# A change to a kernel

A Trainium2 kernel in raw Bass. Each change is traced through the code before it is run; then its result is given, and at the end why.

## The inputs

From the reference program:

~~~python
D_MODEL = 1024
BATCH = 1
SEQ = 256
DEPTH = 2
N_META = 16
N_EVEN = (DEPTH + 1) // 2
N_ODD = DEPTH // 2
EPS = 1e-5
D_SSD = D_MODEL // 2
SSD_HEADDIM = 64
SSD_HEADS = D_SSD // SSD_HEADDIM
SSD_GROUPS = 2
SSD_STATE = 128
SSD_CONV = 5
SSD_CHUNK = 128
SSD_CONV_DIM = D_SSD + 2 * SSD_GROUPS * SSD_STATE
D_DIFF = D_MODEL // 2
DIFF_HEADDIM = 64
DIFF_HEADS = D_DIFF // (2 * DIFF_HEADDIM)
ROPE_THETA = 500000.0
ROPE_DIM = DIFF_HEADDIM // 4
Q_BLOCK = 128
IN_AB = D_SSD + SSD_CONV_DIM + 2 * SSD_HEADS + 3 * D_DIFF
D_HYENA = D_MODEL
HYENA_SHORT = 3
HYENA_BANDS = 16
HYENA_EMB = 2 * HYENA_BANDS + 1
HYENA_FILTER_WIDTH = 64
HYENA_SHIFT = 0.05
HYENA_TARGET = 1e-2
HYENA_FAST_DECAY = 0.3
HYENA_SLOW_DECAY = 1.5
D_FF = 2816
N_EXPERTS = 8
TOP_K = 2
D_FF_EXPERT = 3584
kernel_name = 'hybrid_ssd_diffattn_hyena_moe_encoder'
F32 = jnp.float32
~~~

The reference program's inputs, by name, type and shape:

~~~text
x: float32 [1, 256, 1024]
meta_tokens: float32 [16, 1024]
norm_mix_even: float32 [1, 1024]
w_in_ab: float32 [1, 1024, 3088]
ssd_conv_w: float32 [1, 5, 1024]
ssd_conv_b: float32 [1, 1024]
ssd_a_log: float32 [1, 2, 8]
ssd_dt_bias: float32 [1, 2, 8]
ssd_d: float32 [1, 2, 8]
ssd_norm_w: float32 [1, 512]
diff_lambda: float32 [1, 4, 64]
diff_subln_w: float32 [1, 128]
w_out_ab: float32 [1, 1024, 1024]
norm_ffn_even: float32 [1, 1024]
ffn_w_gate: float32 [1, 1024, 2816]
ffn_w_up: float32 [1, 1024, 2816]
ffn_w_down: float32 [1, 2816, 1024]
norm_mix_odd: float32 [1, 1024]
hy_w_in: float32 [1, 1024, 3072]
hy_b_in: float32 [1, 3072]
hy_conv_w: float32 [1, 3, 3072]
hy_conv_b: float32 [1, 3072]
hy_f_w1: float32 [1, 33, 64]
hy_f_b1: float32 [1, 64]
hy_f_w2: float32 [1, 64, 64]
hy_f_b2: float32 [1, 64]
hy_f_w3: float32 [1, 64, 64]
hy_f_b3: float32 [1, 64]
hy_f_w4: float32 [1, 64, 2048]
hy_f_freq: float32 [1, 3, 64]
hy_skip: float32 [1, 1024]
hy_w_out: float32 [1, 1024, 1024]
hy_b_out: float32 [1, 1024]
norm_ffn_odd: float32 [1, 1024]
moe_router: float32 [1, 1024, 8]
moe_w_gate: float32 [1, 8, 1024, 3584]
moe_w_up: float32 [1, 8, 1024, 3584]
moe_w_down: float32 [1, 8, 3584, 1024]
final_norm: float32 [1024]
~~~

## The kernel

This version passes the check below. Parts that the changes do not touch are left out, as marked.

~~~python
from contextlib import ExitStack
import math
import numpy as np
# ... lines 4 to 9 stand in the diff
ACT = mybir.ActivationFunctionType
AX = mybir.AxisListType
P = 128
D = 1024
KT = D // P
SEQ = 256
META = 16
T = SEQ + META
# ... lines 18 to 22 left out
FF = 2816
FFT = FF // P
FEXP = 3584
NE = 8
HY = 3 * D
# ... lines 28 to 36 stand in the diff
ROUND = 12582912.0
C_NME, C_CW, C_CB, C_SNW, C_SUB, C_NFE, C_NMO, C_BIN, C_SKIP, C_BOUT, C_A = 0, 8, 48, 56, 60, 61, 69, 77, 101, 109, 117
# ... lines 39 to 45 stand in the diff
    K_AT[_name] = (_at, _n)
    _at += _n
K_ALL = _at
K_FIRST = K_AT["uf"][0]
def shape_constants():
    f32 = np.float32
    c = np.zeros((P, K_ALL), f32)
    def put(name, a):
        at, n = K_AT[name]
        c[:a.shape[0], at:at + n] = a.reshape(a.shape[0], n)
# ... lines 56 to 63 left out
    pos = np.arange(T, dtype=f32)
# ... lines 65 to 79 left out
    put("cf", tiles(np.cos(w).astype(f32)))
    put("sf", tiles(np.sin(w).astype(f32)))
    put("ci", tiles((np.cos(w[META:]).T / T).astype(f32)))
    put("si", tiles((np.sin(w[META:]).T / T).astype(f32)))
    us = (np.arange(SEQ)[:, None] < np.arange(SEQ)[None, :]).astype(f32)
# ... lines 85 to 92 stand in the diff
    ang = (f32(2.0 * math.pi) * pos / f32(T))[:, None] * bands[None, :]
    zpos = np.ascontiguousarray(np.concatenate([t[:, None], np.cos(ang), -np.sin(ang)], axis=-1).T.astype(f32))
    lo, hi = math.log(1e-2) / 1.5, math.log(1e-2) / 0.3
    deltas = np.abs(np.linspace(lo, hi, D, dtype=f32))
    window = (np.exp(-t[:, None] * deltas[None, :]) + f32(0.05)).astype(f32)
    return {"k_table": c, "k_sel8": sel8, "k_zpos": zpos, "k_window": np.ascontiguousarray(tiles(window))}
class Steps:
    def __init__(self, eng, chain):
        self.eng, self.chain, self.count, self.i, self.per = eng, chain, {}, None, {}
    def __call__(self, ins, sem=None):
        sem = self.chain if sem is None else sem
        ins.then_inc(sem, 1)
        n = self.count[id(sem)] = self.count.get(id(sem), 0) + 1
        self.eng.wait_ge(sem, n if self.i is None or id(sem) not in self.per else self.per[id(sem)] * self.i + n)
    def credit(self, sem, n):
        self.count[id(sem)] = self.count.get(id(sem), 0) + n
    def loop(self, i, per):
        self.i, self.per = i, {id(s): k for s, k in per}
        self.start = dict(self.count)
    def end(self, times):
        for s, k in self.per.items():
            assert self.count.get(s, 0) - self.start.get(s, 0) == k, (self.count.get(s, 0), self.start.get(s, 0), k)
            self.count[s] = self.start.get(s, 0) + k * times
        self.i = None
def tile_order():
    order = []
    def add(group, first, n=1):
        order.extend((group, k) for k in range(first, first + n))
# ... lines 121 to 158 left out
    add("vspec", 0, 12)
    add("inv", 0, 8)
    add("ho", 0, 8)
    add("ss4", 0)
# ... lines 163 to 169 stand in the diff
CREDIT = {"hy": 8, "gate": 4, "up": 4}
def trunk(nc, A, out):
    ctx = ExitStack()
    with ctx:
        sems = {}
        def sem(name):
            if name not in sems:
                sems[name] = ctx.enter_context(nc.semaphore(name))
            return sems[name]
        def sb(name, shape, dt=F32):
            return ctx.enter_context(nc.sbuf_tensor(name, shape, dt))
        ps = [ctx.enter_context(nc.psum_tensor(f"ps{i}", [P, 512], F32)) for i in range(8)]
        hT = sb("hT", [P, KT, T])
# ... lines 183 to 191 left out
        eps = sb("eps", [P, 1])
        bcast = sb("bcast", [P, 16 + 16 + 256 + 16 + 4])
        lam = sb("lam", [P, 8])
        wdt = sb("wdt", [P, KT, 16])
# ... lines 196 to 204 stand in the diff
            return a.rearrange("p (a b) -> p a b", a=dims[0]) if dims else a
# ... lines 206 to 212 stand in the diff
            n = a * (b or 1) * (c or 1)
            assert at + n <= arena_n, (at, n)
            v = arena[:, at:at + n]
            if c:
                return v.rearrange("p (a b c) -> p a b c", a=a, b=b)
            return v.rearrange("p (a b) -> p a b", a=a) if b else v
# ... lines 219 to 245 left out
        KR = area(0, 3, D)
        KI = area(3072, 3, D)
        kfb = area(6144, 3, 2 * D)
        KE = area(12288, 3, D)
        KO = area(15360, 3, D)
# ... lines 251 to 254 left out
        pad = area(12672, 8, T + 2)
        vtok = area(14864, 3, D)
        YR = area(17936, 3, D)
        YI = area(21008, 3, D)
# ... lines 259 to 279 stand in the diff
            return ps[n % 8]
        def used(group):
            return sem("used_" + group)
        block = ctx.enter_context(nc.Block())
# ... lines 284 to 317 left out
        slot_in = [sem(f"slot{i}_in") for i in range(RING)]
        def slot(n, k=KT):
            return ring[:, n % RING, 0:k * 256].rearrange("p (k n) -> p k n", k=k)
        moe = {n: A[n] for n in ("moe_w_gate", "moe_w_up", "moe_w_down")}
        @block.sync
        def _(sp):
            for n, (src, k) in enumerate(stream):
                if n >= RING:
                    sp.wait_ge(sem("tile_ready"), NUMBER[last_tile(n - RING)] + 1)
                if n == B_FF + 8:
                    sp.dma_start(win, A["k_window"]).then_inc(sem("window_in"), 16)
# ... lines 329 to 354 stand in the diff
            for tt in range(2):
                sp.wait_ge(sem("out_ready"), 2 * tt + 2)
                sp.dma_start(out[0, tt * P:(tt + 1) * P, :], osb2[:, tt, :]).then_inc(sem("out_done"), 16)
            sp.wait_ge(sem("out_done"), 32)
        @block.gpsimd
        def _(pool):
            g = Steps(pool, sem("pool_chain"))
            g(nc.gpsimd.memset(ones[:], 1.0), sem("pool_consts"))
            g(nc.gpsimd.memset(eps[:], EPS), sem("pool_consts"))
            g(nc.gpsimd.memset(zero16[:], 0.0), sem("pool_consts"))
# ... lines 365 to 372 left out
            for k in range(6):
# ... lines 374 to 376 left out
                g(nc.gpsimd.tensor_tensor(YR[0:n, k // 2, c], prod[0:n, 0, :], prod[0:n, 1, :], ALU.subtract), sem("spec_ready"))
                g(nc.gpsimd.tensor_tensor(YI[0:n, k // 2, c], prod[0:n, 2, :], prod[0:n, 3, :], ALU.add), sem("spec_ready"))
        @block.scalar
        def _(act):
            a = Steps(act, sem("act_chain"))
            act.dma_start(ktab[:, 0:K_FIRST], A["k_table"][:, 0:K_FIRST]).then_inc(sem("ident_in"), 16)
            act.dma_start(xtok, A["x"][0].rearrange("(t p) d -> p t d", p=P)).then_inc(sem("x_in"), 16)
            act.dma_start(mtok[0:META, :], A["meta_tokens"]).then_inc(sem("x_in"), 16)
# ... lines 385 to 402 left out
            for which, at, src in rows:
                act.dma_start(prow[at:at + src.shape[0], which, :], src).then_inc(sem("param_in"), 16)
# ... lines 405 to 412 left out
            act.dma_start(d_in, A["ssd_d"].rearrange("e a h -> e (a h)").partition_broadcast(P)).then_inc(sem("dt_in"), 16)
# ... lines 414 to 420 left out
            def copy(group, k, dst, part=P, cols=slice(0, T), scale=1.0):
                t = ready(act, group, k)
                a(nc.scalar.activation(dst, t[0:part, cols], ACT.Copy, scale=scale), used(group))
# ... lines 424 to 426 left out
            def square(lo, hi, toks=slice(0, T)):
                a(nc.scalar.activation(sq[:, lo:hi, toks], hT[:, lo:hi, toks], ACT.Square), sem("act_squares"))
# ... lines 429 to 550 left out
            a(nc.scalar.activation(kfb[0:META, 2, :], kfb[0:META, 2, :], ACT.Abs), sem("kabs_ready"))
            for k in range(12):
                ft, half = k // 4, k % 2
                n = TOKS[ft][1]
                dst = KR if k % 4 < 2 else KI
# ... lines 556 to 561 left out
            with act.Fori(0, 3) as i:
                a.loop(i, [(used("hy"), 8), (sem("tap0_ready"), 8)])
                for b in range(8):
# ... lines 565 to 570 left out
                    a(nc.scalar.activation(hyc[:, bass.ds(j, 1), :].rearrange("p a t -> p (a t)"), pad[:, b, 0:T], ACT.Identity,
                                           bias=par[:, bass.ds(j + C_HCB, 1)], scale=par[:, bass.ds(j + C_HCW, 1)]), sem("tap0_ready"))
                a.end(3)
            for k in range(6):
                tt, half = k // 2, k % 2
# ... lines 576 to 578 left out
            square(0, 4, slice(META, T))
            t = ready(act, "ss4", 0)
            a(nc.scalar.activation(rstd[:, 0:SEQ], t[:, 0:SEQ], ACT.Sqrt, bias=eps[:, 0:1], scale=1.0 / D), used("ss4"))
            act.wait_ge(sem("logit_shift"), 1)
# ... lines 583 to 614 stand in the diff
        def _(dve):
            v = Steps(dve, sem("dve_chain"))
            V = nc.vector
            def mult_add(out_, in0, scalar, in1, s=None, op0=ALU.mult, op1=ALU.add):
                v(V.scalar_tensor_tensor(out=out_, in0=in0, scalar=scalar, in1=in1, op0=op0, op1=op1), s)
# ... lines 620 to 628 left out
            V.memset(crd[:, 0:1], 0.0).then_inc(used("up"), CREDIT["up"])
            V.memset(crd[:, 1:2], 0.0).then_inc(sem("taps_ready"), 8)
# ... lines 631 to 638 left out
            v(V.tensor_reduce(lam[:, 1:2], lam_in[:, 128:192], AX.X, ALU.add), sem("lam_sums"))
# ... lines 640 to 643 left out
            for j in range(8):
# ... lines 645 to 650 left out
                for k in range(1, CONV):
                    mult_add(c, xp[:, j, k:k + T], w(k), c, sem("conv_ready") if k == CONV - 1 else None)
# ... lines 653 to 656 left out
            mult_add(dtw[:, 1, :], dtw[:, 0, :], -1.0, dtw[:, 0, :], sem("dt_raw"), ALU.mult, ALU.max)
            dve.wait_ge(sem("dt_log"), 1)
            mult_add(dtw[:, 4, :], dtw[:, 0, :], 0.0, dtw[:, 3, :], sem("dt_ready"), ALU.max, ALU.add)
            for tt in range(3):
                mult_add(dtw[:, 5, 16 * tt:16 * tt + 16], dtw[:, 4, 16 * tt:16 * tt + 16], -1.0, dtw[:, 7, 0:16], sem("a_vec_ready"), ALU.mult, ALU.mult)
# ... lines 662 to 666 left out
            for h in range(HEADS):
# ... lines 668 to 673 left out
                v(V.tensor_tensor(m[0:META, 2, :], m[0:META, 2, :], RB[0:META, h % 2, 2, :], ALU.add), sem("decay_sum"))
# ... lines 675 to 681 left out
                v(V.tensor_tensor(m[0:META, 2, :], m[0:META, 2, :], wt[0:META, 2, :], ALU.mult), sem("m_ready"))
# ... lines 683 to 691 left out
            for g in range(2):
                dve.wait_ge(used("gss"), g + 1)
                v(V.reciprocal(sq[:, 4 + g, :], sq[:, 4 + g, :]))
                for k in range(2 * g, 2 * g + 2):
                    mult_add(cat[:, k, :], ysb[:, k, :], par[:, C_SNW + k:C_SNW + k + 1], sq[:, 4 + g, :], sem("cat_ready"), ALU.mult, ALU.mult)
# ... lines 697 to 728 left out
            for k in range(4):
                dve.wait_ge(used("oss"), k + 1)
                v(V.reciprocal(sq[:, 4 + k, :], sq[:, 4 + k, :]))
                mult_add(cat[:, 4 + k, :], osb[:, k, :], lam[:, 5:6], sq[:, 4 + k, :], sem("cat_ready"), ALU.mult, ALU.mult)
# ... lines 733 to 738 left out
            V.memset(crd[:, 2:3], 0.0).then_inc(used("gate"), CREDIT["gate"])
# ... lines 740 to 755 left out
                v(V.tensor_tensor(hT[:, j, :], hT[:, j, :], t[:, 0:T], ALU.add), used("down"))
# ... lines 757 to 773 left out
            for pp, ts in ((P, slice(0, 2)), (META, slice(2, 3))):
                v(V.tensor_tensor(KE[0:pp, ts, :], kfb[0:pp, ts, 0:D], kfb[0:pp, ts, D:2 * D], ALU.add))
                v(V.tensor_tensor(KO[0:pp, ts, :], kfb[0:pp, ts, 0:D], kfb[0:pp, ts, D:2 * D], ALU.subtract), sem("keo_ready"))
            dve.wait_ge(sem("kabs_ready"), 1)
            for pp, ts in ((P, slice(0, 2)), (META, slice(2, 3))):
                v(V.tensor_tensor(kfb[0:pp, ts, 0:D], kfb[0:pp, ts, 0:D], kfb[0:pp, ts, D:2 * D], ALU.add), sem("kabs_sum"))
# ... lines 780 to 784 left out
            V.memset(crd[:, 4:5], 0.0).then_inc(used("hy"), CREDIT["hy"])
            v.credit(sem("taps_ready"), 8)
            with dve.Fori(0, 3) as i:
                v.loop(i, [(sem("taps_ready"), 8), (sem("dve_chain"), 8)])
                for b in range(8):
# ... lines 790 to 793 left out
                    mult_add(o, pad[:, b, 2:2 + T], par[:, bass.ds(j + C_HCW + 48, 1)], o, sem("taps_ready"))
                v.end(3)
            v(V.tensor_tensor(hyc[:, 8:16, :], hyc[:, 8:16, :], hyc[:, 0:8, :], ALU.mult), sem("v_ready"))
            for k in range(6):
                ft, half = k // 2, k % 2
# ... lines 799 to 807 left out
                v(V.tensor_tensor(prod[0:n, 2, :], KR[0:n, ft, c], ti[0:n, :], ALU.mult), sem("prod_ready"))
            for j in range(8):
                t = ready(dve, "inv", j)
                v(V.tensor_scalar(ytmp[:, 0, :], hyc[:, 8 + j, META:T], par[:, C_SKIP + j:C_SKIP + j + 1], None, ALU.mult))
# ... lines 812 to 827 stand in the diff
            for tt in range(2):
                l = lg[:, NE * tt:NE * tt + NE]
                l_f = l.rearrange("p (a f) -> p a f", a=1).to_broadcast([P, NE, NE])
                l_e = l.rearrange("p (e a) -> p e a", a=1).to_broadcast([P, NE, NE])
# ... lines 832 to 834 left out
                v(V.tensor_scalar(sh[:, NE * tt:NE * tt + NE], l, m1[:, tt:tt + 1], None, ALU.subtract), sem("logit_shift") if tt == 1 else None)
# ... lines 836 to 840 left out
            v(V.tensor_scalar(pick, rank, 1.5, None, ALU.is_lt), sem("pick_ready"))
            dve.wait_ge(sem("gate_exp"), 1)
            v(V.tensor_tensor(ex, ex, pick, ALU.mult))
            for tt in range(2):
# ... lines 845 to 917 stand in the diff
            f = Steps(dve, sem("final_chain"))
            f(V.reciprocal(rstd[:, 0:SEQ], rstd[:, 0:SEQ]))
            for k in range(KT):
                f(V.scalar_tensor_tensor(out=xn[:, k, 0:SEQ], in0=hT[:, k, META:T], scalar=par[:, C_FIN + k:C_FIN + k + 1],
                                         in1=rstd[:, 0:SEQ], op0=ALU.mult, op1=ALU.mult), sem("final_xn"))
            for k in range(4):
                dve.wait_ge(sem("final_turn"), k + 1)
                f(V.tensor_copy(osb2[:, k // 2, 512 * (k % 2):512 * (k % 2) + 512], ps[1 + k][:, :]), sem("out_ready"))
        @block.tensor
        def _(pe):
            def open_tile(group, k):
                n = NUMBER[(group, k)]
                if n >= 8:
                    g, j = ORDER[n - 8]
                    if g == "vspec":
                        pe.wait_ge(sem("prod_ready"), 2 * j + 2)
                    else:
                        pe.wait_ge(used(g), j + 1 + CREDIT.get(g, 0))
                return ps[n % 8]
            def close(ins):
                ins.then_inc(sem("tile_ready"), 1)
            def mm(o, l, r, start=True, stop=True):
                return nc.tensor.matmul(o, l, r, start=start, stop=stop)
            def turn(o, src, n=P):
                return nc.tensor.transpose(o, src, ident[0:n, 0:n])
            def arrived(n):
                pe.wait_ge(slot_in[n % RING], 16 * (n // RING + 1))
# ... lines 945 to 1056 left out
                    o = open_tile("at", 3 * h + kt)
# ... lines 1058 to 1100 left out
                        o2 = [open_tile("down", 2 * b + j) for j in range(2)]
# ... lines 1102 to 1122 left out
            for k in range(12):
                f0, nf = TOKS[k // 4]
                table, src = (CF, KE) if k % 4 < 2 else (SF, KO)
# ... lines 1126 to 1143 left out
            with pe.Fori(0, 3) as i:
                for b in range(4):
                    n = B_HY + b
                    pe.wait_ge(slot_in[n % RING], 16 * (n // RING + 1) + 16 * i)
# ... lines 1148 to 1162 left out
            for k in range(12):
                f0, nf = TOKS[k // 4]
                half = k // 2 % 2
# ... lines 1166 to 1195 left out
            o = open_tile("pos", 0)
            pick = rt[:, 64:80]
            for tt in range(2):
                for st in range(2):
                    mm(o[:, NE * tt:NE * tt + NE], US[:, st, P * tt:P * tt + P], pick[:, NE * st:NE * st + NE], st == 0, st == 1)
# ... lines 1201 to 1277 stand in the diff
            last.then_inc(sem("final_ss"), 1)
            pe.wait_ge(sem("final_xn"), KT)
            for k in range(4):
                for c in range(4):
# ... lines 1282 to 1303 left out
~~~

## The check

Each version is built for the chip and then run in the instruction-level simulator with its race detector on. The run must end, and the outputs must be finite and agree with the reference within bounds. A version can fail by a data race, a semaphore race, a deadlock, NaN or inf, wrong values, a read of memory that it has not written, or a refusal by the build. The simulator fills memory that was never written with NaN and refuses most reads of bytes that still belong to an earlier tile. The race detector takes semaphore waits and drains, with what follows from them, as order. Queue order serves between TensorE's matmuls and transposes, except in the row-tile case below; on another engine it does not order a compute instruction's write after an earlier compute instruction's read, whatever the distance. It also counts as data races, when nothing orders them, two engines on one PSUM bank and 32-partition quadrant, reads included; two matmuls from different row tiles of one tiling mode into one bank and quadrant; and two Pool instructions in which different Q7 cores both read or both write the same 16 partitions, the cores being counted from each operand's start partition. A wait on an engine's compute instruction covers its earlier compute instructions. Most reads of SBUF or PSUM bytes last written under another tensor's name are refused, padding included.

## Change 1, to the kernel above

~~~diff
--- before.py
+++ after.py
@@ -4,6 +4,7 @@
 import concourse.bass as bass
 from concourse import mybir
 F32 = mybir.dt.float32
+F32R = mybir.dt.float32r
 BF16 = mybir.dt.bfloat16
 I32 = mybir.dt.int32
 ALU = mybir.AluOpType
@@ -28,9 +29,10 @@
 SHORT = 3
 RING = 4
 SLOT = 11 * 256
-CAP = 96
+CAP = 128
 STAGES = FEXP // 256
-ITEMS = 2 * NE
+LATER = 2 * SEQ // (CAP + 1)
+ITEMS = NE + LATER
 LAMBDA_INIT = 0.8 - 0.6 * math.exp(-0.3 * 0)
 TWO_PI_A = 6.28125
 TWO_PI_B = 2.0 * math.pi - TWO_PI_A
@@ -39,7 +41,8 @@
 C_HCW, C_HCB, C_NFO, C_FIN, C_B = 128, 200, 224, 232, 240
 C_FV = 256
 K_SIZES = [("ident", P), ("perm", P), ("cos", T), ("sin", T), ("uf", 3 * T), ("ub", 3 * T), ("cf", 3 * T), ("sf", 3 * T),
-           ("ci", 3 * SEQ), ("si", 3 * SEQ), ("us", 2 * SEQ), ("iota", CAP), ("tri", NE * NE), ("cand", 2 * ITEMS)]
+           ("ci", 3 * SEQ), ("si", 3 * SEQ), ("us", 2 * SEQ), ("iota", CAP), ("tri", NE * NE),
+           ("nth", LATER * NE), ("expert", LATER * NE)]
 K_AT = {}
 _at = 0
 for _name, _n in K_SIZES:
@@ -85,8 +88,8 @@
     put("us", us.reshape(2, P, SEQ).transpose(1, 0, 2))
     put("iota", np.tile(np.arange(CAP, dtype=f32), (P, 1)))
     put("tri", np.tile((np.arange(NE)[:, None] > np.arange(NE)[None, :]).astype(f32).reshape(1, -1), (P, 1)))
-    cand = np.stack([np.tile(np.arange(NE), 2), np.repeat([CAP, 2 * CAP], NE)]).astype(f32)
-    put("cand", np.tile(cand.reshape(1, -1), (P, 1)))
+    put("nth", np.tile(np.repeat(np.arange(LATER), NE).astype(f32), (P, 1)))
+    put("expert", np.tile(np.tile(np.arange(NE), LATER).astype(f32), (P, 1)))
     sel8 = np.repeat(np.eye(HEADS, dtype=f32), P, axis=1)
     t = pos / f32(T - 1)
     bands = np.linspace(1e-4, 15, 16, dtype=f32)
@@ -163,7 +166,6 @@
     add("logit", 0)
     add("xk", 0, 4)
     add("pos", 0)
-    add("gt", 0, 4)
     return order
 ORDER = tile_order()
 NUMBER = {key: n for n, key in enumerate(ORDER)}
@@ -196,9 +198,31 @@
         fw1 = sb("fw1", [33, 64])
         fw23 = sb("fw23", [64, 2, 64])
         router = sb("router", [P, KT, NE])
-        ring = sb("ring", [P, RING, SLOT])
+        crd = sb("crd", [P, 16])
+        zero16 = sb("zero16", [P, 512], BF16)
+        tabf = sb("tabf", [1, 16])
+        tab = sb("tab", [1, 16], I32)
         arena_n = 25344
-        arena = sb("arena", [P, arena_n])
+        with ExitStack() as early:
+            arena = early.enter_context(nc.sbuf_tensor("arena", [P, arena_n], F32))
+            ring = early.enter_context(nc.sbuf_tensor("ring", [P, RING, SLOT], F32))
+        with ExitStack() as early:
+            raw = early.enter_context(nc.sbuf_tensor("raw", [P, 2, 3, 2048], F32))
+        w_lo = sb("w_lo", [P, 2, 3, 2048], F32R)
+        w_hi = sb("w_hi", [P, 2, 3, 2048], F32R)
+        xg_hi = sb("xg_hi", [P, KT, CAP], F32R)
+        xg_lo = sb("xg_lo", [P, KT, CAP], F32R)
+        eh_hi = sb("eh_hi", [P, 2, 2, CAP], F32R)
+        eh_lo = sb("eh_lo", [P, 2, 2, CAP], F32R)
+        xtk = sb("xtk", [P, 2, D])
+        ye = sb("ye", [P, D])
+        esg = sb("esg", [P, 2, 256])
+        eh = sb("eh", [P, 2, 256])
+        SEL = sb("SEL", [P, 2, CAP])
+        SELG = sb("SELG", [P, 2, CAP])
+        GT = sb("GT", [P, SEQ])
+        rt = sb("rt", [P, 1024])
+        osb2 = sb("osb2", [P, 2, D])
         def const(name, *dims):
             at, n = K_AT[name]
             a = ktab[:, at:at + n]
@@ -206,7 +230,7 @@
         ident, perm, cosT, sinT = const("ident"), const("perm"), const("cos"), const("sin")
         UF, UB, CF, SF = (const(n, 3) for n in ("uf", "ub", "cf", "sf"))
         CI, SI, US = const("ci", 3), const("si", 3), const("us", 2)
-        iota, tri, cand = const("iota"), const("tri", NE), const("cand", 2)
+        iota, tri, nth, expert = const("iota"), const("tri", NE), const("nth", LATER), const("expert", LATER)
         dt_bias, a_log, lam_in = bcast[:, 0:16], bcast[:, 16:32], bcast[:, 32:288]
         d_in, dskip = bcast[:, 288:304], bcast[:, 304:308]
         def area(at, a, b=None, c=None):
@@ -259,21 +283,6 @@
         prod = area(12672, 4, 512)
         invn = area(24080, 8)
         ytmp = area(24088, 2, SEQ)
-        ering = area(0, 2, 3 * 2048)
-        SEL = area(12288, 2, ITEMS, CAP)
-        SELG = area(15360, 2, ITEMS, CAP)
-        GT = area(18432, ITEMS, SEQ)
-        xtk = ring[:, 0, 0:2048].rearrange("p (a b) -> p a b", a=2)
-        xg = ring[:, 1, 0:KT * CAP].rearrange("p (a b) -> p a b", a=KT)
-        ye = ring[:, 1, 1024:2048]
-        esg = ring[:, 2, 0:384].rearrange("p (a b) -> p a b", a=2)
-        eh = ring[:, 2, 384:768].rearrange("p (a b) -> p a b", a=2)
-        rt = ring[:, 2, 768:2816]
-        osb2 = ring[:, 3, 0:2048].rearrange("p (a b) -> p a b", a=2)
-        crd = sb("crd", [P, 16])
-        zero16 = sb("zero16", [P, 512], BF16)
-        tabf = sb("tabf", [1, 16])
-        tab = sb("tab", [1, 16], I32)
         def ready(eng, group, k):
             n = NUMBER[(group, k)]
             eng.wait_ge(sem("tile_ready"), n + 1)
@@ -329,26 +338,40 @@
                     sp.dma_start(fw4[0:64, :], A["hy_f_w4"][0]).then_inc(sem("window_in"), 16)
                 sp.dma_start(slot(n, k), src).then_inc(slot_in[n % RING], 16)
             sp.wait_ge(sem("hyena_done"), 1)
-            def item(i, e):
-                with sp.Fori(0, STAGES // 2) as q:
-                    for p in range(2):
-                        s = 14 * i + 2 * q + p
-                        g = ering[:, p, 0:2048].rearrange("p (k n) -> p k n", k=KT)
-                        u = ering[:, p, 2048:4096].rearrange("p (k n) -> p k n", k=KT)
-                        d = ering[:, p, 4096:6144].rearrange("p (k n) -> p k n", k=2)
-                        sp.wait_ge(sem("gu_done"), s + 1)
-                        for w, dst in (("moe_w_gate", g), ("moe_w_up", u)):
-                            src = moe[w][0, bass.ds(e, 1), :, bass.ds(512 * q + 256 * p, 256)]
-                            sp.dma_start(dst, src.rearrange("e (k p) n -> p (e k) n", p=P)).then_inc(sem(f"gu_in{p}"), 16)
-                        sp.wait_ge(sem("down_done"), s + 1)
-                        src = moe["moe_w_down"][0, bass.ds(e, 1), bass.ds(512 * q + 256 * p, 256), :]
-                        sp.dma_start(d, src.rearrange("e (k p) n -> p (e k) n", p=P)).then_inc(sem(f"d_in{p}"), 16)
-            with sp.Fori(0, NE) as i:
+            def load(part, i, e, q, p, wait):
+                if wait:
+                    sp.wait_ge(sem(f"{part}_used"), 14 * i + 2 * q + p - 1)
+                c = bass.ds(512 * q + 256 * p, 256)
+                name = {"g": "moe_w_gate", "u": "moe_w_up", "d": "moe_w_down"}[part]
+                src = moe[name][0, bass.ds(e, 1), c, :] if part == "d" else moe[name][0, bass.ds(e, 1), :, c]
+                at = "gud".index(part)
+                dst = raw[:, p, at, :].rearrange("p (k n) -> p k n", k=2 if part == "d" else KT)
+                sp.dma_start(dst, src.rearrange("e (k p) n -> p (e k) n", p=P)).then_inc(sem(f"{part}_in{p}"), 16)
+            def item(i, e, first=False):
+                for p in range(2):
+                    load("g", i, e, 0, p, not first)
+                    load("u", i, e, 0, p, not first)
+                load("d", i, e, 0, 0, not first)
+                load("g", i, e, 1, 0, True)
+                load("u", i, e, 1, 0, True)
+                load("d", i, e, 0, 1, not first)
+                load("g", i, e, 1, 1, True)
+                load("u", i, e, 1, 1, True)
+                load("d", i, e, 1, 0, True)
+                with sp.Fori(0, STAGES // 2 - 2) as q:
+                    load("g", i, e, q + 2, 0, True)
+                    load("u", i, e, q + 2, 0, True)
+                    load("d", i, e, q + 1, 1, True)
+                    load("g", i, e, q + 2, 1, True)
+                    load("u", i, e, q + 2, 1, True)
+                    load("d", i, e, q + 2, 0, True)
+                load("d", i, e, STAGES // 2 - 1, 1, True)
+            item(0, 0, True)
+            with sp.Fori(1, NE) as i:
                 item(i, i)
-            sp.wait_ge(sem("later_count"), 1)
-            more = sp.value_load(tab[0:1, 0:1], min_val=0, max_val=NE)
+            sp.wait_ge(sem("later_table"), 1)
+            more = sp.value_load(tab[0:1, 0:1], min_val=0, max_val=LATER)
             with sp.If(more > 0):
-                sp.wait_ge(sem("later_table"), 1)
                 with sp.Fori(0, more) as j:
                     e = sp.value_load(tab[0:1, bass.ds(j + 1, 1)], min_val=0, max_val=NE - 1)
                     item(j + NE, e)
@@ -583,32 +606,56 @@
             a(nc.scalar.activation(rt[:, 32:48], rt[:, 16:32], ACT.Exp), sem("gate_exp"))
             for k in range(4):
                 copy("xk", k, xtk[:, k // 2, 512 * (k % 2):512 * (k % 2) + 512], P, slice(0, 512))
-            for k in range(4):
-                copy("gt", k, GT[0:CAP, 2 * k:2 * k + 2, :].rearrange("p a b -> p (a b)"), CAP, slice(0, 512))
-            def item(i):
-                act.wait_ge(sem("gather_ready"), 2 * i + 2)
-                a(nc.scalar.activation(xg[:, 4:8, :].rearrange("p a b -> p (a b)"), ps[7][:, 0:4 * CAP], ACT.Copy), sem("xg_act"))
-                with act.Fori(0, STAGES // 2) as q:
+            def high(part, i, q, p):
+                act.wait_ge(sem(f"{part}_in{p}"), 16 * (7 * i + q + 1))
+                at = "gud".index(part)
+                nc.scalar.activation(w_hi[:, p, at, :], raw[:, p, at, :], ACT.Copy).then_inc(sem(f"{part}_high"), 1)
+            def silu(n, p):
+                act.wait_ge(sem("g_used"), n + 1)
+                nc.scalar.activation(esg[:, p, :], ps[p][:, 0:256], ACT.Silu).then_inc(sem("sg_ready"), 1)
+            def turned_high(n, p):
+                act.wait_ge(sem("turned"), n + 1)
+                nc.scalar.activation(eh_hi[:, p].rearrange("p a b -> p (a b)"), ps[2 + p][:, 0:256], ACT.Copy).then_inc(sem("eh_high"), 1)
+            def half_ye(i):
+                act.wait_ge(sem("ye_ready"), i)
+                nc.scalar.activation(ye[:, 512:1024], ps[5][:, :], ACT.Copy).then_inc(sem("ye_act"), 1)
+            def item(i, first=False):
+                high("g", i, 0, 0)
+                if not first:
+                    turned_high(14 * i - 1, 1)
+                high("u", i, 0, 0)
+                for half in range(2):
+                    act.wait_ge(sem("gather_ready"), 2 * i + half + 1)
+                    nc.scalar.activation(xg_hi[:, 4 * half:4 * half + 4, :].rearrange("p a b -> p (a b)"), ps[6 + half][:, :],
+                                         ACT.Copy).then_inc(sem("xg_high"), 1)
+                high("g", i, 0, 1)
+                if not first:
+                    half_ye(i)
+                high("u", i, 0, 1)
+                with act.Fori(0, STAGES // 2 - 1) as q:
                     for p in range(2):
-                        act.wait_ge(sem("gu_done"), 14 * i + 2 * q + p + 3)
-                        nc.scalar.activation(esg[:, p, :], ps[p][:, 0:2 * CAP], ACT.Silu).then_inc(sem("sg_ready"), 1)
-                act.wait_ge(sem("ye_ready"), i + 1)
-                a(nc.scalar.activation(ye[0:CAP, 512:1024], ps[5][0:CAP, :], ACT.Copy), sem("ye_act"))
-            with act.Fori(0, NE) as i:
-                a.loop(i, [(sem("xg_act"), 1), (sem("ye_act"), 1)])
+                        silu(14 * i + 2 * q + p, p)
+                        high("d", i, q, p)
+                        turned_high(14 * i + 2 * q + p, p)
+                        high("g", i, q + 1, p)
+                        high("u", i, q + 1, p)
+                silu(14 * i + 12, 0)
+                high("d", i, 6, 0)
+                turned_high(14 * i + 12, 0)
+                silu(14 * i + 13, 1)
+                high("d", i, 6, 1)
+                act.wait_ge(sem("gt_turned"), i + 1)
+                nc.scalar.activation(GT[:], ps[2][:, 256:512], ACT.Copy).then_inc(sem("gt_ready"), 1)
+            item(0, True)
+            with act.Fori(1, NE) as i:
                 item(i)
-                a.end(NE)
-            act.wait_ge(sem("later_count"), 1)
-            more = act.value_load(tab[0:1, 0:1], min_val=0, max_val=NE)
+            act.wait_ge(sem("later_table"), 1)
+            more = act.value_load(tab[0:1, 0:1], min_val=0, max_val=LATER)
             with act.If(more > 0):
-                for k in range(4):
-                    act.wait_ge(sem("later_gt"), k + 1)
-                    a(nc.scalar.activation(GT[0:CAP, NE + 2 * k:NE + 2 * k + 2, :].rearrange("p a b -> p (a b)"), ps[2 + k % 2][0:CAP, :],
-                                           ACT.Copy), sem("later_gt_used"))
                 with act.Fori(0, more) as j:
-                    a.loop(j, [(sem("xg_act"), 1), (sem("ye_act"), 1)])
                     item(j + NE)
-                    a.end(1)
+            turned_high(14 * more + (14 * NE - 1), 1)
+            half_ye(more + NE)
             act.wait_ge(sem("final_ss"), 1)
             a(nc.scalar.activation(rstd[:, 0:SEQ], ps[0][:, 0:SEQ], ACT.Sqrt, bias=eps[:, 0:1], scale=1.0 / D), sem("final_root"))
         @block.vector
@@ -812,16 +859,17 @@
                 mult_add(ytmp[:, 1, :], t[:, 0:SEQ], invn[:, j:j + 1], ytmp[:, 0, :], used("inv"))
                 v(V.tensor_tensor(xn[:, j, 0:SEQ], ytmp[:, 1, :], hyc[:, 16 + j, META:T], ALU.mult), sem("yh_ready"))
             v(V.memset(crd[:, 5:6], 0.0), sem("hyena_done"))
-            V.memset(crd[:, 6:7], 0.0).then_inc(sem("gu_done"), 2)
-            V.memset(crd[:, 7:8], 0.0).then_inc(sem("down_done"), 2)
             for j in range(8):
                 t = ready(dve, "ho", j)
                 mult_add(hT[:, j, META:T], t[:, 0:SEQ], par[:, C_BOUT + j:C_BOUT + j + 1], hT[:, j, META:T], used("ho"), ALU.add, ALU.add)
             square(4, 8, sem("dve_squares"), slice(META, T))
             norm("ss4", C_NFO, slice(META, T), sem("xn4_ready"))
             lg, sh, ex = rt[:, 0:16], rt[:, 16:32], rt[:, 32:48]
-            rank, pick, gatev, posm = rt[:, 48:64], rt[:, 64:80], rt[:, 80:96], rt[:, 96:112]
+            rank, pick = rt[:, 48:64], rt[:, 64:80]
             m1 = rt[:, 112:128]
+            NI = ITEMS + 1
+            place, gatev = rt[:, 384:384 + 2 * NI], rt[:, 416:416 + 2 * NI]
+            place3, gate3 = place.rearrange("p (t i) -> p t i", t=2), gatev.rearrange("p (t i) -> p t i", t=2)
             gt_, eq_ = rt[:, 128:256], rt[:, 256:384]
             t = ready(dve, "logit", 0)
             v(V.tensor_copy(lg, t[:, 0:16]), used("logit"))
@@ -845,73 +893,110 @@
                 e = slice(NE * tt, NE * tt + NE)
                 v(V.tensor_reduce(m1[:, 2 + tt:3 + tt], ex[:, e], AX.X, ALU.add))
                 v(V.reciprocal(m1[:, 4 + tt:5 + tt], m1[:, 2 + tt:3 + tt]))
-                v(V.tensor_scalar(gatev[:, e], ex[:, e], m1[:, 4 + tt:5 + tt], None, ALU.mult))
+                v(V.tensor_scalar(gatev[:, NI * tt:NI * tt + NE], ex[:, e], m1[:, 4 + tt:5 + tt], None, ALU.mult))
             t = ready(dve, "pos", 0)
-            mult_add(posm, t[:, 0:16], 1.0, pick, None, ALU.add, ALU.mult)
-            v(V.tensor_scalar(posm, posm, -1.0, None, ALU.add))
-            flag, fpos, ek = rt[:, 384:400], rt[:, 400:416], rt[:, 416:432]
-            v(V.tensor_scalar(flag[:, 0:8], t[:, 16:24], float(CAP) + 0.5, None, ALU.is_gt))
-            v(V.tensor_scalar(flag[:, 8:16], t[:, 16:24], 2.0 * CAP + 0.5, None, ALU.is_gt), used("pos"))
+            v(V.memset(place, -1.0))
+            mult_add(place3[:, :, 0:NE], t[:, 0:16].rearrange("p (t e) -> p t e", t=2), 1.0,
+                     pick.rearrange("p (t e) -> p t e", t=2), None, ALU.add, ALU.mult)
+            v(V.tensor_scalar(place3[:, :, 0:NE], place3[:, :, 0:NE], -1.0, None, ALU.add))
+            def column(table, tt, i):
+                return table[:, NI * tt + i:NI * tt + i + 1] if isinstance(i, int) else table[:, bass.ds(i + NI * tt, 1)]
+            def select(i):
+                for tt in range(2):
+                    V.tensor_scalar(SEL[:, tt, :], iota, column(place, tt, i), None, ALU.is_equal).then_inc(sem("sel_ready"), 1)
+            select(0)
+            flag, nth_at, hit, prod3, place2 = (rt[:, a:a + n] for a, n in ((448, 8), (456, 8), (464, 24), (488, 24), (512, 16)))
+            hit3, prod3 = hit.rearrange("p (k e) -> p k e", k=LATER), prod3.rearrange("p (k e) -> p k e", k=LATER)
+            def over_k(a):
+                return a.rearrange("p (k e) -> p k e", k=1).to_broadcast([P, LATER, NE])
+            v(V.tensor_scalar(flag, t[:, 16:24], float(CAP) + 0.5, None, ALU.is_gt), used("pos"))
             v(V.tensor_reduce(tabf[0:1, 0:1], flag[0:1, :], AX.X, ALU.add))
-            v(V.tensor_copy(tab[0:1, 0:1], tabf[0:1, 0:1]), sem("later_count"))
-            for e in range(NE):
+            v(V.tensor_tensor_scan(nth_at, flag, flag, 0.0, ALU.add, ALU.bypass))
+            v(V.tensor_tensor(nth_at, nth_at, flag, ALU.subtract))
+            v(V.tensor_tensor(hit3, over_k(nth_at), nth, ALU.is_equal))
+            v(V.tensor_tensor(hit3, hit3, over_k(flag), ALU.mult))
+            v(V.tensor_tensor(prod3, hit3, expert, ALU.mult))
+            v(V.tensor_reduce(tabf[0:1, 1:1 + LATER], prod3[0:1], AX.X, ALU.add))
+            v(V.tensor_copy(tab[0:1, 0:1 + LATER], tabf[0:1, 0:1 + LATER]), sem("later_table"))
+            v(V.tensor_scalar(place2.rearrange("p (t e) -> p t e", t=2), place3[:, :, 0:NE], -float(CAP), None, ALU.add))
+            for tt in range(2):
+                v(V.tensor_tensor(prod3, hit3, over_k(place2[:, NE * tt:NE * tt + NE]), ALU.mult))
+                v(V.tensor_reduce(place3[:, tt, NE:ITEMS], prod3, AX.X, ALU.add))
+                v(V.tensor_tensor(prod3, hit3, over_k(gatev[:, NI * tt:NI * tt + NE]), ALU.mult))
+                v(V.tensor_reduce(gate3[:, tt, NE:ITEMS], prod3, AX.X, ALU.add))
+            def low(part, i, q, p):
+                dve.wait_ge(sem(f"{part}_high"), 14 * i + 2 * q + p + 1)
+                at = "gud".index(part)
+                V.tensor_tensor(w_lo[:, p, at, :], raw[:, p, at, :], w_hi[:, p, at, :].bitcast(F32), ALU.subtract).then_inc(sem(f"{part}_split"), 1)
+            def hidden(n, p):
+                dve.wait_ge(sem("sg_ready"), n + 1)
+                dve.wait_ge(sem("u_used"), n + 1)
+                V.tensor_tensor(eh[:, p, :], esg[:, p, :], ps[p][:, 256:512], ALU.mult).then_inc(sem("h_ready"), 1)
+            def turned_low(n, p):
+                dve.wait_ge(sem("eh_high"), n + 1)
+                V.tensor_tensor(eh_lo[:, p].rearrange("p a b -> p (a b)"), ps[2 + p][:, 0:256],
+                                eh_hi[:, p].rearrange("p a b -> p (a b)").bitcast(F32), ALU.subtract).then_inc(sem("eh_split"), 1)
+            def half_ye(i):
+                dve.wait_ge(sem("ye_ready"), i)
+                V.tensor_copy(ye[:, 0:512], ps[4][:, :]).then_inc(sem("ye_dve"), 1)
+            def add_result(i, c):
+                dve.wait_ge(sem("comb_ready"), 4 * i - 4 + c + 1)
+                V.tensor_tensor(hT[:, 2 * c:2 * c + 2, META:T], hT[:, 2 * c:2 * c + 2, META:T],
+                                ps[6 + c % 2][:, :].rearrange("p (a b) -> p a b", a=2), ALU.add).then_inc(sem("comb_used"), 1)
+            def stage(i, q, p, ahead=True, turn_too=True):
+                low("d", i, q, p)
+                if turn_too:
+                    turned_low(14 * i + 2 * q + p, p)
+                if ahead:
+                    low("g", i, q + 1, p)
+                    low("u", i, q + 1, p)
+            def item(i, first=False):
+                low("g", i, 0, 0)
+                if not first:
+                    turned_low(14 * i - 1, 1)
+                low("u", i, 0, 0)
+                for half in range(2):
+                    dve.wait_ge(sem("xg_high"), 2 * i + half + 1)
+                    k = slice(4 * half, 4 * half + 4)
+                    V.tensor_tensor(xg_lo[:, k, :].rearrange("p a b -> p (a b)"), ps[6 + half][:, :],
+                                    xg_hi[:, k, :].rearrange("p a b -> p (a b)").bitcast(F32), ALU.subtract).then_inc(sem("xg_split"), 1)
+                low("g", i, 0, 1)
+                if not first:
+                    half_ye(i)
+                low("u", i, 0, 1)
+                hidden(14 * i, 0)
+                if not first:
+                    add_result(i, 0)
+                    add_result(i, 1)
+                stage(i, 0, 0)
+                hidden(14 * i + 1, 1)
+                if not first:
+                    add_result(i, 2)
+                    add_result(i, 3)
                 for tt in range(2):
-                    c = NE * tt + e
-                    v(V.tensor_scalar(SELG[:, tt, e, :], iota, posm[:, c:c + 1], gatev[:, c:c + 1], ALU.is_equal, ALU.mult), sem("selg_ready"))
-            for e in range(NE):
-                for tt in range(2):
-                    c = NE * tt + e
-                    v(V.tensor_scalar(SEL[:, tt, e, :], iota, posm[:, c:c + 1], None, ALU.is_equal), sem("sel_ready"))
-            V.memset(crd[:, 8:9], 0.0).then_inc(sem("comb_used"), 4)
-            v.credit(sem("comb_used"), 4)
-            def item(i):
-                dve.wait_ge(sem("gather_ready"), 2 * i + 1)
-                V.tensor_copy(xg[:, 0:4, :].rearrange("p a b -> p (a b)"), ps[6][:, 0:4 * CAP]).then_inc(sem("xg_dve"), 1)
-                with dve.Fori(0, STAGES // 2) as q:
+                    V.tensor_scalar(SELG[:, tt, :], iota, column(place, tt, i), column(gatev, tt, i), ALU.is_equal, ALU.mult).then_inc(sem("selg_ready"), 1)
+                select(i + 1)
+                stage(i, 0, 1)
+                with dve.Fori(0, STAGES // 2 - 2) as q:
                     for p in range(2):
-                        dve.wait_ge(sem("sg_ready"), 14 * i + 2 * q + p + 1)
-                        V.tensor_tensor(eh[:, p, :], esg[:, p, :], ps[p][:, 2 * CAP:4 * CAP], ALU.mult).then_inc(sem("h_ready"), 1)
-                dve.wait_ge(sem("ye_ready"), i + 1)
-                v(V.tensor_copy(ye[0:CAP, 0:512], ps[4][0:CAP, :]), sem("ye_dve"))
-                for c, bank in enumerate((6, 7, 2, 3)):
-                    dve.wait_ge(sem("comb_ready"), 4 * i + c + 1)
-                    v(V.tensor_tensor(hT[:, 2 * c:2 * c + 2, META:T], hT[:, 2 * c:2 * c + 2, META:T],
-                                      ps[bank][:, :].rearrange("p (a b) -> p a b", a=2), ALU.add), sem("comb_used"))
-            per = [(sem("ye_dve"), 1), (sem("comb_used"), 4)]
-            with dve.Fori(0, NE) as i:
-                v.loop(i, per)
+                        hidden(14 * i + 2 * q + 2 + p, p)
+                        stage(i, q + 1, p)
+                hidden(14 * i + 12, 0)
+                stage(i, 6, 0, ahead=False)
+                hidden(14 * i + 13, 1)
+                stage(i, 6, 1, ahead=False, turn_too=False)
+            item(0, True)
+            with dve.Fori(1, NE) as i:
                 item(i)
-                v.end(NE)
-            more = dve.value_load(tab[0:1, 0:1], min_val=0, max_val=NE)
+            more = dve.value_load(tab[0:1, 0:1], min_val=0, max_val=LATER)
             with dve.If(more > 0):
-                u = Steps(dve, sem("later_chain"))
-                scan = rt[:, 432:448]
-                u(V.tensor_tensor_scan(fpos, flag, flag, 0.0, ALU.add, ALU.bypass))
-                u(V.tensor_tensor(fpos, fpos, flag, ALU.subtract))
-                for k in range(NE):
-                    u(V.scalar_tensor_tensor(out=scan, in0=fpos, scalar=float(k), in1=flag, op0=ALU.is_equal, op1=ALU.mult))
-                    u(V.tensor_tensor(ek, scan, cand[:, 0, :], ALU.mult))
-                    u(V.tensor_reduce(tabf[0:1, 1 + k:2 + k], ek[0:1, :], AX.X, ALU.add))
-                    for tt in range(2):
-                        for half in range(2):
-                            e = slice(NE * half, NE * half + NE)
-                            src = slice(NE * tt, NE * tt + NE)
-                            u(V.tensor_tensor(ek[:, e], posm[:, src], cand[:, 1, e], ALU.subtract))
-                        u(V.tensor_tensor(ek, ek, scan, ALU.mult))
-                        u(V.tensor_reduce(m1[:, 8:9], ek, AX.X, ALU.add))
-                        for half in range(2):
-                            e = slice(NE * half, NE * half + NE)
-                            src = slice(NE * tt, NE * tt + NE)
-                            u(V.tensor_tensor(ek[:, e], gatev[:, src], scan[:, e], ALU.mult))
-                        u(V.tensor_reduce(m1[:, 9:10], ek, AX.X, ALU.add))
-                        u(V.tensor_scalar(SEL[:, tt, NE + k, :], iota, m1[:, 8:9], None, ALU.is_equal))
-                        u(V.tensor_scalar(SELG[:, tt, NE + k, :], iota, m1[:, 8:9], m1[:, 9:10], ALU.is_equal, ALU.mult), sem("later_sel"))
-                u(V.tensor_copy(tab[0:1, 1:1 + NE], tabf[0:1, 1:1 + NE]), sem("later_table"))
                 with dve.Fori(0, more) as j:
-                    v.loop(j, per)
                     item(j + NE)
-                    v.end(1)
-            dve.wait_ge(sem("comb_used"), 4 * more + 4 + 4 * NE)
+            turned_low(14 * more + (14 * NE - 1), 1)
+            half_ye(more + NE)
+            for c in range(4):
+                add_result(more + NE, c)
+            dve.wait_ge(sem("comb_used"), 4 * more + 4 * NE)
             V.tensor_tensor(sq[:, :, 0:SEQ], hT[:, :, META:T], hT[:, :, META:T], ALU.mult).then_inc(sem("final_squares"), 1)
             dve.wait_ge(sem("final_root"), 1)
             dve.wait_ge(sem("final_squares"), 1)
@@ -1201,77 +1286,97 @@
             for st in range(2):
                 last = mm(o[:, 16:24], ones[:], pick[:, NE * st:NE * st + NE], st == 0, st == 1)
             close(last)
-            for k in range(4):
-                o = open_tile("gt", k)
-                pe.wait_ge(sem("selg_ready"), 4 * k + 4)
-                for e in range(2):
-                    for tt in range(2):
-                        last = turn(o[0:CAP, SEQ * e + P * tt:SEQ * e + P * tt + P], SELG[:, tt, 2 * k + e, :])
-                close(last)
-            def item(i):
-                pe.wait_ge(sem("comb_used"), 4 * i + 2)
+            def product(o, hi, lo, w, start, stop):
+                mm(o, hi, w[0], start, False)
+                mm(o, hi, w[1], False, False)
+                return mm(o, lo, w[0], False, stop)
+            def columns(part, n, p):
+                pe.wait_ge(sem(f"{part}_split"), n + 1)
+                at = "gud".index(part)
+                w = [a[:, p, at, :].rearrange("p (k n) -> p k n", k=KT) for a in (w_hi, w_lo)]
+                for k in range(KT):
+                    last = product(ps[p][:, 256 * at:256 * at + 256], xg_hi[:, k, :], xg_lo[:, k, :], [a[:, k, :] for a in w], k == 0, k == KT - 1)
+                last.then_inc(sem(f"{part}_used"), 1)
+            def turn_hidden(n, p):
+                pe.wait_ge(sem("h_ready"), n + 1)
+                for j in range(2):
+                    last = turn(ps[2 + p][:, P * j:P * j + P], eh[:, p, P * j:P * j + P])
+                last.then_inc(sem("turned"), 1)
+            def down(n, p, end=False):
+                pe.wait_ge(sem("d_split"), n + 1)
+                pe.wait_ge(sem("eh_split"), n + 1)
+                w = [a[:, p, 2, :].rearrange("p (k n) -> p k n", k=2) for a in (w_hi, w_lo)]
+                for half in range(2):
+                    for j in range(2):
+                        last = product(ps[4 + half][:, :], eh_hi[:, p, j, :], eh_lo[:, p, j, :],
+                                       [a[:, j, 512 * half:512 * half + 512] for a in w], False, end and j == 1)
+                last.then_inc(sem("ye_ready" if end else "d_used"), 1)
+            def add_result(i, c):
+                if c >= 2:
+                    pe.wait_ge(sem("comb_used"), 4 * i - 4 + c - 1)
+                for d in range(2):
+                    last = mm(ps[6 + c % 2][:, SEQ * d:SEQ * d + SEQ], ye[:, P * (2 * c + d):P * (2 * c + d) + P], GT[:])
+                last.then_inc(sem("comb_ready"), 1)
+            def item(i, first=False):
+                if not first:
+                    turn_hidden(14 * i - 1, 1)
+                    pe.wait_ge(sem("comb_used"), 4 * i - 4)
+                pe.wait_ge(sem("sel_ready"), 2 * i + 2)
                 for d in range(KT):
                     for tt in range(2):
-                        last = mm(ps[6 + d // 4][:, CAP * (d % 4):CAP * (d % 4) + CAP], xtk[:, tt, P * d:P * d + P],
-                                  SEL[:, tt, bass.ds(i, 1), :].rearrange("p a c -> p (a c)"), tt == 0, tt == 1)
+                        last = mm(ps[6 + d // 4][:, CAP * (d % 4):CAP * (d % 4) + CAP], xtk[:, tt, P * d:P * d + P], SEL[:, tt, :], tt == 0, tt == 1)
                     if d % 4 == 3:
                         last.then_inc(sem("gather_ready"), 1)
-                pe.wait_ge(sem("xg_dve"), i + 1)
-                pe.wait_ge(sem("xg_act"), i + 1)
+                if not first:
+                    down(14 * i - 1, 1, end=True)
+                pe.wait_ge(sem("xg_split"), 2 * i + 2)
+                columns("g", 14 * i, 0)
+                columns("u", 14 * i, 0)
+                if not first:
+                    pe.wait_ge(sem("ye_dve"), i)
+                    pe.wait_ge(sem("ye_act"), i)
+                    pe.wait_ge(sem("gt_ready"), i)
+                    add_result(i, 0)
+                    add_result(i, 1)
+                columns("g", 14 * i + 1, 1)
+                turn_hidden(14 * i, 0)
+                columns("u", 14 * i + 1, 1)
+                if not first:
+                    add_result(i, 2)
+                    add_result(i, 3)
                 for bank in (4, 5):
-                    nc.tensor.matmul(ps[bank][0:CAP, :], zero16[:, 0:CAP], zero16[:], start=True, stop=False)
-                with pe.Fori(0, STAGES // 2) as q:
+                    nc.tensor.matmul(ps[bank][:, :], zero16[:, 0:CAP], zero16[:], start=True, stop=False)
+                down(14 * i, 0)
+                with pe.Fori(0, STAGES // 2 - 1) as q:
                     for p in range(2):
-                        pe.wait_ge(sem(f"gu_in{p}"), 32 * (7 * i + q + 1))
-                        for part in range(2):
-                            w = ering[:, p, 2048 * part:2048 * part + 2048].rearrange("p (k n) -> p k n", k=KT)
-                            for j in range(2):
-                                c = CAP * (2 * part + j)
-                                for k in range(KT):
-                                    last = mm(ps[p][:, c:c + CAP], w[:, k, P * j:P * j + P], xg[:, k, :], k == 0, k == KT - 1)
-                        last.then_inc(sem("gu_done"), 1)
-                    for p in range(2):
-                        pe.wait_ge(sem(f"d_in{p}"), 16 * (7 * i + q + 1))
-                        pe.wait_ge(sem("h_ready"), 14 * i + 2 * q + p + 1)
-                        w = ering[:, p, 4096:6144].rearrange("p (k n) -> p k n", k=2)
-                        for j in range(2):
-                            for half in range(2):
-                                last = nc.tensor.matmul(ps[4 + half][0:CAP, :], eh[:, p, CAP * j:CAP * j + CAP],
-                                                        w[:, j, 512 * half:512 * half + 512], start=False, stop=False)
-                        last.then_inc(sem("down_done"), 1)
-                for bank in (4, 5):
-                    last = nc.tensor.matmul(ps[bank][0:CAP, :], zero16[:, 0:CAP], zero16[:], start=False, stop=True)
-                last.then_inc(sem("ye_ready"), 1)
-                pe.wait_ge(sem("ye_dve"), i + 1)
-                pe.wait_ge(sem("ye_act"), i + 1)
-                pe.wait_ge(sem("comb_used"), 4 * i + 4)
-                for c, bank in enumerate((6, 7, 2, 3)):
-                    for d in range(2):
-                        last = mm(ps[bank][:, SEQ * d:SEQ * d + SEQ], ye[0:CAP, P * (2 * c + d):P * (2 * c + d) + P],
-                                  GT[0:CAP, bass.ds(i, 1), :].rearrange("p a t -> p (a t)"))
-                    last.then_inc(sem("comb_ready"), 1)
+                        n = 14 * i + 2 * q + 2 + p
+                        columns("g", n, p)
+                        turn_hidden(n - 1, 1 - p)
+                        columns("u", n, p)
+                        down(n - 1, 1 - p)
+                pe.wait_ge(sem("selg_ready"), 2 * i + 2)
+                for tt in range(2):
+                    last = turn(ps[2][:, SEQ + P * tt:SEQ + P * tt + P], SELG[:, tt, :])
+                last.then_inc(sem("gt_turned"), 1)
             pe.wait_ge(used("logit"), 1)
             pe.wait_ge(used("pos"), 1)
             pe.wait_ge(used("xk"), 4)
-            pe.wait_ge(used("gt"), 4)
-            pe.wait_ge(sem("sel_ready"), 2 * NE)
-            with pe.Fori(0, NE) as i:
+            item(0, True)
+            with pe.Fori(1, NE) as i:
                 item(i)
-            pe.wait_ge(sem("later_count"), 1)
-            more = pe.value_load(tab[0:1, 0:1], min_val=0, max_val=NE)
+            pe.wait_ge(sem("later_table"), 1)
+            more = pe.value_load(tab[0:1, 0:1], min_val=0, max_val=LATER)
             with pe.If(more > 0):
-                pe.wait_ge(sem("comb_used"), 4 * NE + 4)
-                for k in range(4):
-                    pe.wait_ge(sem("later_sel"), 4 * k + 4)
-                    if k >= 2:
-                        pe.wait_ge(sem("later_gt_used"), k - 1)
-                    for e in range(2):
-                        for tt in range(2):
-                            last = turn(ps[2 + k % 2][0:CAP, SEQ * e + P * tt:SEQ * e + P * tt + P], SELG[:, tt, NE + 2 * k + e, :])
-                    last.then_inc(sem("later_gt"), 1)
-                pe.wait_ge(sem("later_gt_used"), 4)
                 with pe.Fori(0, more) as j:
                     item(j + NE)
+            turn_hidden(14 * more + (14 * NE - 1), 1)
+            down(14 * more + (14 * NE - 1), 1, end=True)
+            i = more + NE
+            pe.wait_ge(sem("ye_dve"), i)
+            pe.wait_ge(sem("ye_act"), i)
+            pe.wait_ge(sem("gt_ready"), i)
+            for c in range(4):
+                add_result(i, c)
             pe.wait_ge(sem("final_squares"), 1)
             for k in range(KT):
                 last = mm(ps[0][:, 0:SEQ], ones[:], sq[:, k, 0:SEQ], k == 0, k == KT - 1)
~~~

### Trace

1. Hunks in order.
 - Imports and sizes: F32R added. CAP 96→128. LATER = 512 // 129 = 3, ITEMS = 11.
 - K_SIZES and shape_constants: `cand` is dropped, `nth` and `expert` (24 words each) added, iota is 128 wide.
 - tile_order: the "gt" tiles go.
 - trunk, allocations: `arena` and `ring` enter an inner stack that closes. `raw` does the same. Then come `w_lo`, `w_hi`, `xg_*`, `eh_*`, `xtk`, `ye`, `esg`, `eh`, `SEL`, `SELG`, `GT`, `rt`, `osb2`.
 - Old ring and arena views (`ering`, `xtk`, `rt`...) are removed.
 - sync: `load` per part, with semaphores `g_in0`, `g_used` and so on.
 - scalar: `high`, `silu`, `turned_high`, `half_ye`, on banks 0-3, 5-7 and GT.
 - vector: routing tables `place`, `gatev`, `tab`; `low`, `hidden`, `turned_low`, `add_result`.
 - tensor: `product`, `columns`, `turn_hidden`, `down`, `add_result`, on banks 0-7.

2. Space. Arena takes 25344*4 = 101376 bytes and ring 4*2816*4 = 45056, 146432 in all. The new tensors: w_lo 49152, w_hi 49152, xg 2*4096, eh_hi/lo 2*2048, xtk 8192, ye 4096, esg and eh 4096, SEL, SELG and GT 3072, rt 4096, osb2 8192. They sum to 142336, which fits under the reused 146432. ktab grows by 48 words, 192 bytes. No space question remains from the growth.

3. Does `w_lo` collide with `raw`? Both have shape [P, 2, 3, 2048], and raw's space is given back just before w_lo is taken, so a stack allocator puts them on the same bytes. `low` writes `w_lo[:, p, at, :]` from `raw[:, p, at, :]`, element for element, so it works in place. The names: the DMA writes raw, ACT and DVE read raw, DVE writes w_lo, PE reads w_lo, then the DMA writes raw again. Each read meets its own name.

4. Is the reload of raw ordered after PE's read of w_lo? Stage n's load waits `g_used` at 14i+2q+p-1. For n = 2 that is 1, so stage 0's gate columns are done; for n = 13 it is 12, covering stages 0 to 11. A buffer is reused two stages on, so it holds. w_hi is rewritten only after that load lands. Closed.

5. Are the old arena and ring bytes free when first rewritten? raw covers words 0-12287, written after `hyena_done`. w_hi covers 12288-24575; its first write waits `g_in0`, which follows the same wait. rt lies at bytes 130048-134144, inside ring slot 2, and is first written after `ready(dve, "logit", 0)`, behind PE's "ho" tiles. xtk is first written after "xk" is ready. The printed waits suffice; the lines that define some early areas are left out.

6. Operands. `mm(o, hi, w[0])` has F32R on both sides. hi is produced by an ACT Copy into F32R, lo by a DVE subtract into F32R. Output is fp32 in PSUM: 256 columns for gate and up, 512 for down. The transposes and `add_result` use plain fp32 on both sides. The subtract for xg and eh has one PSUM input. No illegal operand is visible.

7. Routing table. place has 2*12 words in rt at 384-408, gatev at 416-440, flag at 448. `select(i + 1)` on the last trip reaches index 11 of 12, which the memset to -1 wrote. Index 11 of gatev is not read, since SELG uses i up to 10. Closed.

8. Accumulation flags in bank p. Gate goes to `ps[p][:, 0:256]`, up to `ps[p][:, 256:512]`. Up's start clears the bank's bits only after gate's group is complete, so gate's data stay. In values this is sound. Both halves, however, share one 2 KiB bank and all four quadrants.

9. Question: while up is written, does another engine read the bank? ACT: `act.wait_ge(sem("g_used"), n + 1)`, then `nc.scalar.activation(esg[:, p, :], ps[p][:, 0:256], ACT.Silu)`. `g_used` is incremented by the last gate matmul, before any up matmul of that stage. PE at stage 0 issues `columns("g", 0, 0)` then `columns("u", 0, 0)`, whose only wait is `u_split` ≥ 1.

10. Could some chain order them all the same? First direction, silu(0) before up(0): `u_split` 1 comes from DVE `low("u", 0, 0, 0)`, which waits `u_high` 1, from ACT's `high("u", 0, 0, 0)`. On ACT that stands before the gather copies and before silu(0), so it does not cover silu. Second direction, up(0) before silu(0): ACT before silu(0) waits for `u_in1` at 16, the load of stage 1, issued with no wait on item 0, and for `xg_high`'s inputs. None depends on `u_used` 1. Neither direction is ordered.

11. Middle trip, n = 6. PE: `columns("g", 6, 0)`, `turn_hidden(5, 1)` waiting `h_ready` ≥ 6, then `columns("u", 6, 0)`. `h_ready` 6 is DVE's `hidden(5)`, which needs `sg_ready` 6, from silu(5), not silu(6). ACT before silu(6) ran high for stage 7, whose load waits `u_used` ≥ 6, that is up(5). So up(6) stays unordered with silu(6). For n = 13 ACT's `turned` ≥ 13 gives up(12) and PE's `h_ready` ≥ 13 gives silu(12) only. Every steady stage has the pair.

12. Does the memory rule cover disjoint columns? The Trainium skill's PSUM page says any two engines on one bank and 32-partition quadrant at the same time collide, with disjoint columns included, and that guarding must go by bank. The check counts it too. In the removed code the reader waited for `gu_done`, incremented after both gate and up; that wait goes with the removed block.

13. Other places briefly. `hidden` waits both `sg_ready` and `u_used`, so DVE's read is after up. `turned_high` on banks 2-3 follows `turned`. The GT transposes into `ps[2][:, SEQ:]` come after `down(12)`, whose `eh_split` covers `turned_low(12)`, so bank 2's readers are done. `xg_split` guards banks 6 and 7.

14. Deadlock before the first stage: item 0's loads have no wait for q = 0, and g at q = 1, p = 0 waits `g_used` ≥ 1, met by stage 0. The race is met first, in stage 0 of item 0. The forecast is a PSUM bank race between ACT's Silu read and PE's up matmuls, on every schedule the detector considers.

Verdict before the run: it fails with a data race (chance of passing: 6 in 100).

### Result

The version failed with a data race.

~~~text
PsumBankConflict: PSUM bank conflict (core 0): Activation READ(ps0) and the earlier PE WRITE(ps0) both use PSUM bank 0, partitions 0-31, and nothing orders them: the earlier instruction is PE instruction #1585 and engine Activation is only synchronized with PE instructions through #1566.
Prior Instruction I-5570 :  PE Matmult out=[dt.float32@ps0_set+256:[[512, 128], [1, 256]]] in=[dt.float32r@w_hi_set+3584:[[12288, 128], [1, 256]], dt.float32r@xg_hi_set+768:[[1024, 128], [1, 128]]] start_tensor_calc=False stop_tensor_calc=False tile_size=(128, 128) tile_position=(0, 0) 
Current Instruction I-1687 : ACT Activation wait:S[g_used]>=R[Activation_tmp_1684] out=[dt.float32@esg_set:[[512, 128], [1, 256]]] in=[dt.float32@ps0_set:[[512, 128], [1, 256]], 0, 1, 0] func=ActivationFunctionType.Silu  update:S[sg_ready]++1
~~~

## Trying a fix

Steps 8 to 12 found this: PE #1585, an up matmul on ps0 columns 256 onward, is unordered with Silu, whose `g_used` wait reaches #1566. Silu must wait for `u_used`. Separately, `down(end=True)` omits its `d_used` increment: item 2 needs 27, only 26 arrive.

~~~diff
--- before.py
+++ after.py
@@ -612,5 +612,5 @@
                 nc.scalar.activation(w_hi[:, p, at, :], raw[:, p, at, :], ACT.Copy).then_inc(sem(f"{part}_high"), 1)
             def silu(n, p):
-                act.wait_ge(sem("g_used"), n + 1)
+                act.wait_ge(sem("u_used"), n + 1)
                 nc.scalar.activation(esg[:, p, :], ps[p][:, 0:256], ACT.Silu).then_inc(sem("sg_ready"), 1)
             def turned_high(n, p):
@@ -618,5 +618,5 @@
                 nc.scalar.activation(eh_hi[:, p].rearrange("p a b -> p (a b)"), ps[2 + p][:, 0:256], ACT.Copy).then_inc(sem("eh_high"), 1)
             def half_ye(i):
-                act.wait_ge(sem("ye_ready"), i)
+                act.wait_ge(sem("d_used"), 14 * i)
                 nc.scalar.activation(ye[:, 512:1024], ps[5][:, :], ACT.Copy).then_inc(sem("ye_act"), 1)
             def item(i, first=False):
@@ -938,5 +938,5 @@
                                 eh_hi[:, p].rearrange("p a b -> p (a b)").bitcast(F32), ALU.subtract).then_inc(sem("eh_split"), 1)
             def half_ye(i):
-                dve.wait_ge(sem("ye_ready"), i)
+                dve.wait_ge(sem("d_used"), 14 * i)
                 V.tensor_copy(ye[:, 0:512], ps[4][:, :]).then_inc(sem("ye_dve"), 1)
             def add_result(i, c):
@@ -1311,5 +1311,5 @@
                         last = product(ps[4 + half][:, :], eh_hi[:, p, j, :], eh_lo[:, p, j, :],
                                        [a[:, j, 512 * half:512 * half + 512] for a in w], False, end and j == 1)
-                last.then_inc(sem("ye_ready" if end else "d_used"), 1)
+                last.then_inc(sem("d_used"), 1)
             def add_result(i, c):
                 if c >= 2:
~~~

Silu(n) now follows up(n), which needs only silu(n-1) and the high and low parts made before it, so no cycle arises. `d_used` gains 14 per item, matching the load waits, and 14 * i marks the finished down group for both `half_ye` copies. Without that, item 2's first down load would deadlock. The main risks are numeric bounds, the reused bytes of early areas and a fault in the run-time items. Chance of passing: 77 in 100.

The patched version passed the check.

The run confirms the patched version as a whole (not run on a chip); no run tested the `d_used` hunk alone, and the deadlock stays a hand count. The patch cures the race and gives up overlap of the Silu with its stage's up matmuls. `hidden`'s own `u_used` wait is now redundant. The forecast's "needs only silu(n-1) and the high and low parts" is false: for i of at least 1, up(14i+1) also follows waits on `ye_dve`, `ye_act` and `gt_ready`.

## Why change 1 failed

The rule that decides is the one for PSUM: two engines must be ordered by bank and 32-partition quadrant, disjoint columns included (the Trainium skill's PSUM page, and the check). Before the change `gu_done`, raised after gate and up together, protected the read. A chip would be harmed when the two overlap: the page reports PSUM_COLLISION and mostly wrong data for colliding readers.

The trace in hindsight. Steps 9 to 12 decided it, and they hold: no chain orders the up matmuls against the Silu, and the bank rule covers disjoint columns. The first result reports one such pair in bank 0, #1585 against a wait that reaches #1566, and does not name its stage; nothing in it singles out step 11's stages 6 and 13.

Two tests stopped short. Step 4 followed `g_used` alone, and step 14 looked at item 0, so neither met the missing increment of `down(..., end=True)`: 13 per item, against load waits that advance by 14. The load that would block is n = 28, since the next increment, down(28), needs that same load. The patched version raises `d_used` on all downs. Step 5 left some area definitions to left-out lines.

To carry over. When one wait for two matmul groups is split into one per group, and both groups share a PSUM bank and quadrant, check that a reader of either half on another engine is ordered against both groups: it waits for the later group, or that group waits for the read; and recount every renamed increment against the waits over several loop trips.
